# Value-weight storage for the per-head output products at the tail of the MLA attention pipeline

A Trainium2 kernel in raw Bass, reviewed for correctness before it was run.

## The reference

~~~python
import math
import jax
import jax.numpy as jnp
from jax import lax
import numpy as np
D_MODEL = 1024
BATCH = 1
SEQ = 1024
DEPTH = 2
GRID_W = 64
CTX_LEN = 256
N_MIXERS = 2
MIXER_MLA = 0
MIXER_CONV = 1
N_A = (DEPTH + 1) // 2
N_B = DEPTH // 2
MLA_HEADS = 8
Q_LORA = 384
KV_LORA = 128
NOPE_DIM = 128
ROPE_DIM = 64
V_DIM = 128
QK_DIM = NOPE_DIM + ROPE_DIM
ROPE_THETA = 10000.0
Q_BLOCK = 128
CONV_WIDTH = 31
FFN_DIM = 2816
FFN_CONV_WIDTH = 3
EPS = 1e-6
kernel_name = "hybrid_mla_conformer_dit_block"
def rmsnorm(x, g):
    xf = x.astype(jnp.float32)
    y = xf * lax.rsqrt(jnp.mean(xf * xf, axis=-1, keepdims=True) + EPS)
    return y.astype(x.dtype) * g
def layernorm(x, g, b):
    xf = x.astype(jnp.float32)
    mu = jnp.mean(xf, axis=-1, keepdims=True)
    var = jnp.mean(jnp.square(xf - mu), axis=-1, keepdims=True)
    y = (xf - mu) * lax.rsqrt(var + EPS)
    return y.astype(x.dtype) * g + b
def modulate(h, shift, scale):
    return h * (1 + scale) + shift
def depthwise_conv(x, w):
    k, ch = w.shape
    pad = (k - 1) // 2
    return lax.conv_general_dilated(
        x, w[:, None, :].astype(x.dtype), window_strides=(1,), padding=[(pad, pad)],
        dimension_numbers=("NWC", "WIO", "NWC"), feature_group_count=ch)
def rope_tables(seq_len):
    rows = seq_len // GRID_W
    row = jnp.repeat(jnp.arange(rows, dtype=jnp.float32), GRID_W)
    col = jnp.tile(jnp.arange(GRID_W, dtype=jnp.float32), rows)
    n = ROPE_DIM // 4
    inv = ROPE_THETA ** (-jnp.arange(n, dtype=jnp.float32) / n)
    ang_r = row[:, None] * inv
    ang_c = col[:, None] * inv
    ang = jnp.concatenate([ang_r, ang_r, ang_c, ang_c], axis=-1)
    return jnp.cos(ang), jnp.sin(ang)
def apply_rope_2d(x, cos, sin):
    xf = x.astype(jnp.float32)
    xs = xf.reshape(xf.shape[:-1] + (2, 2, ROPE_DIM // 4))
    rot = jnp.stack([-xs[..., 1, :], xs[..., 0, :]], axis=-2).reshape(xf.shape)
    out = xf * cos[None, :, None, :] + rot * sin[None, :, None, :]
    return out.astype(x.dtype)
def mla_project(h, w_dqkv, g_q, w_uq, g_kv, w_ukv, cos, sin, with_q):
    b, l, _ = h.shape
    if with_q:
        d = h @ w_dqkv
        cq, dkv = d[..., :Q_LORA], d[..., Q_LORA:]
    else:
        dkv = h @ w_dqkv[:, Q_LORA:]
    ckv, kr = dkv[..., :KV_LORA], dkv[..., KV_LORA:]
    kv = (rmsnorm(ckv, g_kv) @ w_ukv).reshape(b, l, MLA_HEADS, NOPE_DIM + V_DIM)
    k_nope, v = kv[..., :NOPE_DIM], kv[..., NOPE_DIM:]
    kr = kr[:, :, None, :]
    if cos is not None:
        kr = apply_rope_2d(kr, cos, sin)
    k = jnp.concatenate([k_nope, jnp.broadcast_to(kr, (b, l, MLA_HEADS, ROPE_DIM))], axis=-1)
    q = None
    if with_q:
        q = (rmsnorm(cq, g_q) @ w_uq).reshape(b, l, MLA_HEADS, QK_DIM)
        q_nope, q_rope = q[..., :NOPE_DIM], q[..., NOPE_DIM:]
        if cos is not None:
            q_rope = apply_rope_2d(q_rope, cos, sin)
        q = jnp.concatenate([q_nope, q_rope], axis=-1)
    return q, k, v
def mla_mixer(h_lat, h_ctx, w_dqkv, g_q, w_uq, g_kv, w_ukv, w_o, cos, sin, ctx_out):
    b, s, _ = h_lat.shape
    scale = 1.0 / math.sqrt(QK_DIM)
    q_lat, k_lat, v_lat = mla_project(h_lat, w_dqkv, g_q, w_uq, g_kv, w_ukv, cos, sin, True)
    q_ctx, k_ctx, v_ctx = mla_project(h_ctx, w_dqkv, g_q, w_uq, g_kv, w_ukv, None, None, ctx_out)
    k_all = jnp.concatenate([k_ctx, k_lat], axis=1).astype(jnp.float32)
    v_all = jnp.concatenate([v_ctx, v_lat], axis=1).astype(jnp.float32)
    n_blk = s // Q_BLOCK
    qb = q_lat.reshape(b, n_blk, Q_BLOCK, MLA_HEADS, QK_DIM).transpose(1, 0, 2, 3, 4)
    def attend_block(q_blk):
        sc = jnp.einsum("bqhd,bkhd->bhqk", q_blk.astype(jnp.float32), k_all) * scale
        p = jax.nn.softmax(sc, axis=-1)
        return jnp.einsum("bhqk,bkhd->bqhd", p, v_all).astype(q_blk.dtype)
    o = lax.map(attend_block, qb)
    o = o.transpose(1, 0, 2, 3, 4).reshape(b, s, MLA_HEADS * V_DIM)
    y_lat = o @ w_o
    y_ctx = None
    if ctx_out:
        sc = jnp.einsum("bqhd,bkhd->bhqk", q_ctx.astype(jnp.float32),
                        k_ctx.astype(jnp.float32)) * scale
        p = jax.nn.softmax(sc, axis=-1)
        oc = jnp.einsum("bhqk,bkhd->bqhd", p, v_ctx.astype(jnp.float32)).astype(h_ctx.dtype)
        y_ctx = oc.reshape(oc.shape[0], oc.shape[1], MLA_HEADS * V_DIM) @ w_o
    return y_lat, y_ctx
def conformer_conv(h, w_pw1, b_pw1, w_dw, b_dw, g_ln, b_ln, w_pw2, b_pw2):
    u = h @ w_pw1 + b_pw1
    a, g = jnp.split(u, 2, axis=-1)
    u = a * jax.nn.sigmoid(g)
    u = depthwise_conv(u, w_dw) + b_dw
    u = jax.nn.silu(layernorm(u, g_ln, b_ln))
    return u @ w_pw2 + b_pw2
def conv_ffn(h, w_up, w_dw, b_dw, w_down):
    u = depthwise_conv(h @ w_up, w_dw) + b_dw
    gate, val = jnp.split(u, 2, axis=-1)
    return (jax.nn.silu(gate) * val) @ w_down
def setup_inputs(seed: int = 0) -> dict:
    key = jax.random.key(seed)
    ks = iter(jax.random.split(key, 40))
    f32 = jnp.float32
    D = D_MODEL
    def nrm(shape, scale):
        return jax.random.normal(next(ks), shape, f32) * scale
    def gain(shape):
        return 1.0 + nrm(shape, 0.05)
    return {
        "x": nrm((BATCH, SEQ, D), 1.0),
        "c": nrm((BATCH, D), 1.0),
        "ctx": nrm((BATCH, CTX_LEN, D), 1.0),
        "c_ctx": nrm((D,), 1.0),
        "w_mod": nrm((DEPTH, D, 6 * D), 0.5 * D ** -0.5),
        "b_mod": nrm((DEPTH, 6 * D), 0.01),
        "g_pre_mix": gain((DEPTH, D)),
        "g_post_mix": gain((DEPTH, D)),
        "g_pre_ffn": gain((DEPTH, D)),
        "g_post_ffn": gain((DEPTH, D)),
        "mla_w_dqkv": nrm((N_A, D, Q_LORA + KV_LORA + ROPE_DIM), D ** -0.5),
        "mla_g_q": gain((N_A, Q_LORA)),
        "mla_w_uq": nrm((N_A, Q_LORA, MLA_HEADS * QK_DIM), Q_LORA ** -0.5),
        "mla_g_kv": gain((N_A, KV_LORA)),
        "mla_w_ukv": nrm((N_A, KV_LORA, MLA_HEADS * (NOPE_DIM + V_DIM)), KV_LORA ** -0.5),
        "mla_w_o": nrm((N_A, MLA_HEADS * V_DIM, D), (MLA_HEADS * V_DIM) ** -0.5),
        "cv_w_pw1": nrm((N_B, D, 2 * D), D ** -0.5),
        "cv_b_pw1": nrm((N_B, 2 * D), 0.01),
        "cv_w_dw": nrm((N_B, CONV_WIDTH, D), CONV_WIDTH ** -0.5),
        "cv_b_dw": nrm((N_B, D), 0.01),
        "cv_g_ln": gain((N_B, D)),
        "cv_b_ln": nrm((N_B, D), 0.01),
        "cv_w_pw2": nrm((N_B, D, D), D ** -0.5),
        "cv_b_pw2": nrm((N_B, D), 0.01),
        "ffn_w_up": nrm((DEPTH, D, 2 * FFN_DIM), D ** -0.5),
        "ffn_w_dw": nrm((DEPTH, FFN_CONV_WIDTH, 2 * FFN_DIM), FFN_CONV_WIDTH ** -0.5),
        "ffn_b_dw": nrm((DEPTH, 2 * FFN_DIM), 0.01),
        "ffn_w_down": nrm((DEPTH, FFN_DIM, D), FFN_DIM ** -0.5),
    }
def reference(x, c, ctx, c_ctx, w_mod, b_mod, g_pre_mix, g_post_mix, g_pre_ffn, g_post_ffn,
              mla_w_dqkv, mla_g_q, mla_w_uq, mla_g_kv, mla_w_ukv, mla_w_o,
              cv_w_pw1, cv_b_pw1, cv_w_dw, cv_b_dw, cv_g_ln, cv_b_ln, cv_w_pw2, cv_b_pw2,
              ffn_w_up, ffn_w_dw, ffn_b_dw, ffn_w_down):
    seq_len = x.shape[1]
    cos, sin = rope_tables(seq_len)
    x_lat, x_ctx = x, ctx
    for i in range(DEPTH):
        kind = i % N_MIXERS
        j = i // N_MIXERS
        ctx_out = any(l % N_MIXERS == MIXER_MLA for l in range(i + 1, DEPTH))
        need_ctx = ctx_out or kind == MIXER_MLA
        m_lat = jnp.split((jax.nn.silu(c) @ w_mod[i] + b_mod[i])[:, None, :], 6, axis=-1)
        h_lat = modulate(rmsnorm(x_lat, g_pre_mix[i]), m_lat[0], m_lat[1])
        h_ctx, m_ctx = None, None
        if need_ctx:
            m_ctx = jnp.split(jax.nn.silu(c_ctx) @ w_mod[i] + b_mod[i], 6, axis=-1)
            h_ctx = modulate(rmsnorm(x_ctx, g_pre_mix[i]), m_ctx[0], m_ctx[1])
        if kind == MIXER_MLA:
            y_lat, y_ctx = mla_mixer(h_lat, h_ctx, mla_w_dqkv[j], mla_g_q[j], mla_w_uq[j],
                                     mla_g_kv[j], mla_w_ukv[j], mla_w_o[j], cos, sin, ctx_out)
        else:
            conv_args = (cv_w_pw1[j], cv_b_pw1[j], cv_w_dw[j], cv_b_dw[j], cv_g_ln[j],
                         cv_b_ln[j], cv_w_pw2[j], cv_b_pw2[j])
            y_lat = conformer_conv(h_lat, *conv_args)
            y_ctx = conformer_conv(h_ctx, *conv_args) if ctx_out else None
        x_lat = x_lat + m_lat[2] * rmsnorm(y_lat, g_post_mix[i])
        h = modulate(rmsnorm(x_lat, g_pre_ffn[i]), m_lat[3], m_lat[4])
        x_lat = x_lat + m_lat[5] * rmsnorm(
            conv_ffn(h, ffn_w_up[i], ffn_w_dw[i], ffn_b_dw[i], ffn_w_down[i]), g_post_ffn[i])
        if ctx_out:
            x_ctx = x_ctx + m_ctx[2] * rmsnorm(y_ctx, g_post_mix[i])
            hc = modulate(rmsnorm(x_ctx, g_pre_ffn[i]), m_ctx[3], m_ctx[4])
            x_ctx = x_ctx + m_ctx[5] * rmsnorm(
                conv_ffn(hc, ffn_w_up[i], ffn_w_dw[i], ffn_b_dw[i], ffn_w_down[i]), g_post_ffn[i])
    return x_lat
_drawn_inputs = setup_inputs
def setup_inputs(seed=0):
    import zlib
    import numpy as np
    out = dict(_drawn_inputs(seed))
    spreads = {}
    factors = {'g_pre_mix': 3.317,
     'g_post_mix': 2.821,
     'g_post_ffn': 2.79,
     'mla_g_q': 8.0,
     'mla_g_kv': 3.296,
     'cv_b_pw1': 30.586,
     'cv_b_dw': 22.934,
     'cv_g_ln': 3.549,
     'cv_b_ln': 38.613,
     'cv_b_pw2': 28.891,
     'ffn_b_dw': 8.0}
    for name, (base, spread) in spreads.items():
        noise = np.random.default_rng([zlib.crc32(name.encode()), seed]).standard_normal(out[name].shape)
        drawn = base * np.exp(spread * noise) if base else spread * noise
        out[name] = jnp.asarray(drawn.astype(out[name].dtype))
    for name, factor in factors.items():
        out[name] = (out[name] * factor).astype(out[name].dtype)
    return out
~~~

## The kernel before

This version failed with a data race:

~~~text
RaceCondition: Single-core race (core 0)
READ(acts_f32r) without proper synchronization with prior op WRITE(acts_f32r) which is DVE instruction #576, but this READ is only synchronized with DVE instructions through #574.
Prior Instruction I-8015 : DVE TensorTensor wait:S[uv_hi]>=8 out=[dt.float32r@acts_f32r_set+6272:[[16384, 128], [1, 128]]] in=[dt.float32@low_set+13696:[[15872, 128], [1, 128]], dt.float32r@acts_f32r_set+6144:[[16384, 128], [1, 128]]] op=AluOpType.subtract  update:S[uv_lo]++1
Current Instruction I-13337 :  PE Matmult wait:S[o_free]>=14 out=[dt.float32@psum_set+3072:[[4096, 128], [1, 256]]] in=[dt.float32r@high_f32r_set+8192:[[9216, 128], [1, 256]], dt.float32r@acts_f32r_set+6272:[[16384, 128], [1, 128]]] start_tensor_calc=True stop_tensor_calc=False tile_size=(128, 128) tile_position=(0, 0) 
~~~

Parts that the change does not touch are left out, as marked.

~~~python
import math
from contextlib import ExitStack
import concourse.bass as bass
from concourse import mybir
P = 128
D = 1024
L = 1024
CTX = 256
KEYS = L + CTX
CB = D // P
HALF = 512
HEADS = 8
ROPE = 64
GRID_W = 64
NKB = KEYS // P
QLORA_B = 3
TAPS = 31
PAD = TAPS // 2
FB = 22
MAIN = FB - 3
EPS = 1e-6
SCALE = 1.0 / math.sqrt(192.0)
U_DQKV, U_HEAD, U_WO = 0, 5, 13
U_FFN = (21, 111)
U_PW1, U_PW2 = 87, 103
UNITS = 177
M_DQKV, M_WO, M_PW1, M_PW2 = 0, 5, 266, 286
M_FFN = (21, 302)
W_WO, W_PW1, W_PW2 = 13, 248, 264
W_FFN = (21, 272)
V_C, V_CCTX, V_BMOD = 0, 8, 16
V_PREMIX, V_POSTMIX, V_PREFFN, V_POSTFFN = 112, 128, 144, 160
V_GQ, V_GKV, V_BPW1, V_WDW, V_BDW, V_GLN, V_BLN, V_BPW2 = 176, 179, 180, 196, 444, 452, 460, 468
V_FW, V_FB = 476, 740
NV = 828
C_MOD, C_MODX, C_SC, C_EPS, C_MX, C_NM, C_RS, C_RI, C_GV, C_AV, C_AX, C_STD, C_RSTD = (
    0, 96, 112, 128, 129, 137, 145, 153, 161, 169, 177, 185, 195)
C_DSH = 205
C_WS = 209
NC_SMALL = C_WS + 15 * 8
MODS = 6 * CB
N_MOD, N_SCALE, N_SHIFT, N_A, N_B, N_KV, N_Q = 0, 0, 32, 64, 80, 96, 106
HALF_TAPS = TAPS // 2 + 1
PE_TAPS, PE_TAPS_LAST = 10, HALF_TAPS - 1
F_A, F_T, F_RT, F_ACCX, F_RAW, F_SQ, F_ACC, F_MD, F_END = 0, 8192, 10240, 11520, 11776, 13824, 15872, 16896, 19968
F_LATSQ = 5632
R_H, R_W, R_G = 19968, 36352, 44544
R_MOD0, R_KRW = 44544, 50688
R_CQ, R_K0, R_V0, R_V1, R_K1, R_PT, R_CKV, R_KR, R_Q = 19968, 26112, 28672, 31232, 33792, 40448, 44544, 47104, 49664
SPARE, MOD_ACC = 52736, 10240
REGIONS = (("low", 0, 15872), ("set", 15872, 19968), ("acts", 19968, 36352), ("weights", 36352, 44544), ("high", 44544, 53760))
T_1, T_2, T_3 = 15872, 44544, 48640
RING, ACC_Y, ACC_X, DIAG = 8192, 10240, 10752, 11264
X_RES, X_RES_LATE = (15872, 44544), 0
SIG, CONV_SUM, TAP_DIAGS, CONV_U, CONV_ACC = 8192, 10240, 15872, 28160, 31360
NEXT_H = (44544, 19968)
S_1, S_6, S_5, S_7, U_G, U_V, MAIN_T, SUMS = 0, 512, 1024, 1536, 2048, 3072, 4096, 6144
FIRST_T, FIRST_SUMS = 8192, (10240, 10752, 11264, SPARE)
PRODUCTS = (("gate", 0, "a"), ("s2", 1, "b"), ("s1", 2, "c"), ("s3", 3, "b"), ("gate", 4, "a"), ("s4", 5, "c"), ("val", 6, "b"))
BANKS = ({"a": 5, "c": 6, "b": 7}, {"a": 1, "c": 2, "b": 3})
# ... lines 61 to 97 left out
LAND = landings()
# ... lines 99 to 108 left out
def squares():
    order = []
    for b in range(4):
        order += [(b, 0, "y", k) for k in range(CB)]
        if b % 2 == 0:
            order += [(b, int(c == "y"), c, k) for c, k in HALF1_ORDER]
        else:
            order += [(b, 0, "x", k) for k in range(CB)] * (b == 1)
# ... lines 117 to 145 left out
SQ_INDEX, SQ_FREED, SQ_SUMS, STAT_BEFORE = squares()
T_BASE = {key: CB * n for n, key in enumerate([(0, 0), (0, 1), (1, 0), (1, 1), ("ln", 0), ("ln", 1), (2, 0), (2, 1)])}
# ... lines 148 to 163 left out
def build(nc, xT, ctxT, units, modw, vecs, ident_d, fold_d, cs_d, outT):
    F32, F32R = mybir.dt.float32, mybir.dt.float32r
    ALU, ACT, AX = mybir.AluOpType, mybir.ActivationFunctionType, mybir.AxisListType
    MUL, ADD, SUB = ALU.mult, ALU.add, ALU.subtract
    xs_d = nc.dram_tensor("residual", (CB, P, L), F32, kind="Internal").ap()
    os_d = nc.dram_tensor("heads_out", (HEADS, P, L), F32, kind="Internal").ap()
    g_d = nc.dram_tensor("gated", (FB, P, L), F32, kind="Internal").ap()
    with ExitStack() as ctx:
        F, R = {}, {}
        for name, at, end in REGIONS:
            if at:
                with nc.sbuf_tensor(f"{name}_f32r", [P, end - at], F32R) as R[at]:
                    pass
            F[at] = ctx.enter_context(nc.sbuf_tensor(name, [P, end - at], F32))
        V = ctx.enter_context(nc.sbuf_tensor("vectors", [P, NV], F32))
        S = ctx.enter_context(nc.sbuf_tensor("small", [P, NC_SMALL], F32))
        ones = ctx.enter_context(nc.sbuf_tensor("ones", [P, P], F32))
        ident = ctx.enter_context(nc.sbuf_tensor("ident", [P, P], F32))
        PS = ctx.enter_context(nc.psum_tensor("psum", [P, 8 * HALF], F32))
        def sem(name):
            return ctx.enter_context(nc.semaphore(name))
# ... lines 185 to 246 left out
        def w(slot, part, at=0, n=L):
            base = R_W + slot * 2 * L if not isinstance(slot, int) or slot < 4 else R_KRW
            return r(base + part * L + at, n)
        def sq(n):
# ... lines 251 to 257 left out
        RT_POST, RT_PRE, STAT = bank(1), bank(7), 3
        RT, RTX, RTKV = PS[:, 4 * HALF:6 * HALF], bank(6, CTX), PS[:, 2 * HALF:2 * HALF + KEYS]
        CQ, CKV, KRT = [f(F_A + k * L) for k in range(3)], f(3072, KEYS), f(4352, KEYS)
        ROWS = f(F_RT)
# ... lines 262 to 269 left out
        ODD_SUM = bank(2)
# ... lines 271 to 302 left out
        def T_raw(t, k):
            return A_half(k if t % 2 else k + 4, int(t in (2, 3)))
        def g_at(j, part):
            if j < 4:
# ... lines 307 to 320 left out
        FOLD = f(F_ACCX, P)
        CS, ROPET, OST = f(F_SQ), [f(F_SQ + L + i * HALF, HALF) for i in range(2)], [f(F_ACC + i * HALF, HALF) for i in range(2)]
        UO, UE, UV = [[f(CONV_U + (3 * s + n) * (HALF + 16), HALF + 16) for s in range(2)] for n in range(3)]
        TAP_E, TAP_O, TAP_V = [[f(CONV_ACC + (3 * s + n) * (HALF + 8), HALF + 1 if n == 0 else HALF) for s in range(2)] for n in range(3)]
        EVEN_2 = f(CONV_ACC + 4 * (HALF + 8), HALF + 1)
        KS = [R_K0, R_K1]
        CT, CT_PS = R_V1, PS[:, 3 * HALF:3 * HALF + KEYS]
        def Pt(n, s):
            return f(F_A + ((n % 2) * 4 + s) * KEYS, KEYS)
        def wait(engine, s, value):
            if not isinstance(value, int) or value > 0:
                engine.wait_ge(s, value)
        KP = [(0, HALF), (HALF, HALF), (2 * HALF, CTX)]
        PIECES = [("q", 0, HALF), ("qr", 0, HALF), ("k", *KP[0]), ("k", *KP[2]), ("k", *KP[1]),
                  ("o", 0, HALF), ("q", HALF, HALF), ("qr", HALF, HALF), ("o", 0, CTX), ("o", CTX, CTX)]
        HI_COUNT = (1, 2, 3, 4, 5, 5, 6, 7)
        PIECES_AT = [[6], [7], [8, 9], []], [[0], [1, 2], [3, 4], [5]]
        TURNS = [[0, 1], [2, 3, 4], [5, 6], [7, 8, 9]]
        WEIGHS = [[7, 8, 9], [0, 1], [2, 3, 4], [5, 6]]
        def piece_at(kind, head, start, n, part):
            base = KS[head % 2] if kind == "k" else {"q": R_Q, "qr": R_Q + 2 * L}[kind]
            return r(base + part * (KEYS if kind == "k" else L) + start, n)
        def value_w(slot, part, n):
            return r(R_K0 + part * P, P) if isinstance(n, int) and n >= 2 * HEADS - 2 else w(slot, part, 7 * P, P)
        def weighed_at(part, start=0, n=HALF):
            return r(SPARE + part * HALF + start, n)
        def active(p, n, scored, weighed):
            return weighed if PIECES[p][0] == "o" else scored and not (isinstance(n, int) and n == 2 * HEADS - 1)
        def counts(n, p):
            steps = {(-1, 4): 2, (0, 7): 3, (1, 4): 2, (2 * HEADS - 2, 9): 6, (2 * HEADS - 1, 5): 3, (2 * HEADS, 9): 6}
            return steps.get((n, p), 1) if isinstance(n, int) else 1
        def out_head(par, i):
            return 2 * i + (par - 2) // 2
        def piece_bank(i, width, first=False):
            return bank(1 + i if first and i in (2, 3) else 6 + i % 2, width)
        FIRST_ORDER = ((0,), (1, 2, 3), (4,))
        def head_of(par, i):
# ... lines 358 to 369 left out
        def _(sp):
# ... lines 371 to 411 left out
            def load_down(layer, turn, j, gated):
                d = dn_item(turn, j) + int(gated)
                if d < 8:
                    sp.wait_ge(w_lo, W_FFN[layer] + 6 + 7 * (MAIN - 2 + d // 4) + 6 + d // 2 % 2)
# ... lines 416 to 440 left out
            def ffn(layer, b):
# ... lines 442 to 445 left out
                for p in range(MAIN):
# ... lines 447 to 449 left out
                    else:
                        for j in (0, 1) if p == MAIN - 2 else (2, 3):
                            load_down(layer, 0, j, False)
                            load_down(layer, 0, j, True)
                    store_g(layer, p + 2)
                for turn in range(4):
                    for j in range(FB):
# ... lines 457 to 459 left out
                        if turn % 2 == 0:
                            load_down(layer, turn, j, True)
                        if turn == 0 and j == 7:
                            store_g(layer, FB - 1)
# ... lines 464 to 531 left out
        def _(pool):
# ... lines 533 to 571 left out
            def mixer(b):
                for k in range(CB):
                    add_square(b, 0, "y", k)
                for c, k in HALF1_ORDER:
                    add_square(b, int(c == "y"), c, k)
                for k in range(CB):
                    add_square(b, 1, "x", k)
# ... lines 579 to 636 left out
        def _(act):
# ... lines 638 to 656 left out
            def square_full(n, src):
                wait(act, sq_used, n - 2 if n < CB else n - 3)
                act.activation(sq(n), src, ACT.Square).then_inc(sq_ready, 1)
            def std(at, width, n, sums, b=7):
                act.wait_ge(sums_out, sums)
                act.activation(S[:, C_STD:C_STD + n], bank(b, n, at), ACT.Sqrt, scale=1.0 / width,
                               bias=S[:, C_EPS:C_EPS + 1]).then_inc(std_ready, 1)
            def h_parts(src, dst, shift):
# ... lines 665 to 725 left out
            def piece_hi(head, par, i, first=False):
                kind, start, width = PIECES[i]
                if kind == "qr":
                    act.wait_ge(fold_done, 2 * head + (start // HALF + 1))
                else:
                    act.wait_ge(pj_done, 10 * head + (i + 1))
                src = piece_bank(i, width, first)
                copy(piece_at(kind, par, start, width, 0), src).then_inc(pj_hi, 1)
            def head_unit(head, c, i, n):
                if not isinstance(n, int) or n < 2 * HEADS - 2:
                    next_unit(head, c, i)
                act.wait_ge(pj_done, 10 * head + 6)
                copy(value_w(c % 2, 0, n), raw(c % 2)[:, 7 * P:]).then_inc(uv_hi, 1)
            def next_unit(head, c, i):
                act.wait_ge(raw_in[(c + 1) % 2], 16 * i + raw_count(U_HEAD + c + 1))
                if isinstance(head, int) and head == 0:
                    act.wait_ge(mm_done, M_DQKV + 2)
                else:
# ... lines 744 to 755 left out
            def out_copy(n, par, i):
                act.wait_ge(pt_free, NKB * n + (4 + NKB))
                act.wait_ge(pj_done, 10 * (2 * i + par // 2) + (6 if par % 2 == 0 else 10))
                copy(weighed_at(0), bank(5)).then_inc(w_sum_hi, 1)
            def step(n, par, i, scored=True, turned=True, weighed=True):
                if isinstance(n, int) and n == 2 * HEADS:
                    for k in range(5):
                        heads_back(k)
                    split(U_WO)
                    split(U_WO + 1)
                for s in range(4):
# ... lines 767 to 778 left out
                    for p in PIECES_AT[par % 2][s]:
                        if PIECES[p][0] != "o" and active(p, n, scored, weighed):
                            piece_hi(head, c, p)
                    if isinstance(n, int) and n == 0 and s == 0:
                        act.wait_ge(ct_done, 1)
                        copy(r(CT, KEYS), CT_PS).then_inc(ct_hi, 1)
                    if scored and s == 1 and par % 2 == 0:
                        head_unit(head, c, i, n)
                    if isinstance(n, int) and n == 2 * HEADS:
                        head_hi(s)
                if isinstance(n, int) and n == 2 * HEADS:
                    for k in (5, 6):
                        heads_back(k)
# ... lines 792 to 795 left out
            def head_hi(k):
                act.wait_ge(blk_in[k], 16)
                copy(h(k, 0), A(k)).then_inc(h_hi, 1)
            piece_hi(0, 0, 0, True)
            act.wait_ge(kr_folded, 1)
            copy(r(R_KR, CTX), bank(5, CTX)).then_inc(lat_hi, 1)
            act.wait_ge(kr_folded, 2)
            copy(r(R_KR + CTX), pair(0)).then_inc(lat_hi, 1)
            for q in (2, 3, 1, 4):
                piece_hi(0, 0, q, True)
            for trips in half_steps(step):
                with act.Fori(0, trips) as i:
# ... lines 808 to 894 left out
            def ffn(layer, b):
# ... lines 896 to 922 left out
                def op_hi(p, i):
# ... lines 924 to 928 left out
                    else:
                        n = int(what[1])
                        act.wait_ge(s_new, 4 * (m0 + p) + n)
                        src = f(FIRST_SUMS[n - 1] if p == 0 else SUMS + (n - 1) * HALF, HALF)
# ... lines 933 to 1126 left out
        def _(dve):
# ... lines 1128 to 1241 left out
            def turn_rotary(head, i):
                kind, start, width = PIECES[i]
                if kind == "qr":
                    dve.wait_ge(pj_done, 10 * head + (i + 1))
                    dve.tensor_tensor(ROPET[start // HALF], bank(6 + i % 2), CS[:, start:start + HALF], MUL).then_inc(pj_t, 1)
            def piece_lo(head, par, i, first=None, n=-1):
                kind, start, width = PIECES[i]
                if kind == "o":
                    dve.wait_ge(pj_done, 10 * head + (i + 1))
                    half = int(i == 5)
                    dve.wait_ge(o_stored[half], 16 * head - 16 * half)
                    dve.tensor_copy(OST[half][:, start:start + width], piece_bank(i, width)).then_inc(pj_free, counts(n, i))
                    return
                dve.wait_ge(pj_hi, 7 * head + (HI_COUNT[i] if first is None else first + 1))
                if kind == "qr":
                    below = piece_at(kind, par, start, width, 0)[ROPE:]
                    dve.tensor_tensor(below, bank(6 + i % 2)[ROPE:], below, SUB).then_inc(pj_free, counts(n, i))
                else:
                    dve.tensor_tensor(piece_at(kind, par, start, width, 1), piece_bank(i, width, first is not None),
                                      piece_at(kind, par, start, width, 0), SUB).then_inc(pj_free, counts(n, i))
            def head_unit(head, c, n):
                other = (c + 1) % 2
                if not isinstance(n, int) or n < 2 * HEADS - 2:
                    dve.wait_ge(w_hi, U_HEAD + 2 + head)
                    dve.tensor_tensor(w(other, 1, 0, 7 * P), raw(other)[:, 0:7 * P], w(other, 0, 0, 7 * P), SUB).then_inc(w_lo, 1)
                dve.wait_ge(uv_hi, head + 1)
                dve.tensor_tensor(value_w(c % 2, 1, n), raw(c % 2)[:, 7 * P:], value_w(c % 2, 0, n), SUB).then_inc(uv_lo, 1)
            def maxes(n, par, s):
                c = (par % 2) * 4 + s
# ... lines 1271 to 1287 left out
            def head_lo(k):
                dve.wait_ge(h_hi, n_h[0] + k + 1)
                dve.tensor_tensor(h(k, 1), A(k), h(k, 0), SUB).then_inc(h_lo, 1)
            def step(n, par, i, scored=True, turned=True, weighed=True):
                for s in range(4):
                    if isinstance(n, int) and n == 2 * HEADS:
                        if s == 0:
                            split(U_WO)
# ... lines 1296 to 1318 left out
                    if s == 0 and weighed:
                        dve.wait_ge(w_sum_hi, n - 1)
                        dve.tensor_tensor(weighed_at(1), bank(5), weighed_at(0), SUB).then_inc(o_free, 1)
                    for p in PIECES_AT[par % 2][s]:
                        if active(p, n, scored, weighed):
                            piece_lo(head, c, p, n=n)
                    if isinstance(n, int) and n == 0 and s == 0:
                        dve.wait_ge(ct_hi, 1)
                        dve.tensor_tensor(r(CT + KEYS, KEYS), CT_PS, r(CT, KEYS), SUB).then_inc(ct_lo, 1)
# ... lines 1328 to 1421 left out
            def ffn(layer, b, post, g_pre=None):
# ... lines 1423 to 1446 left out
                def op_lo(p, i):
# ... lines 1448 to 1450 left out
                    else:
                        n = int(what[1])
                        src = f(FIRST_SUMS[n - 1] if p == 0 else SUMS + (n - 1) * HALF, HALF)
                    dve.wait_ge(w_hi, w0 + 6 + 7 * p + i + 1)
# ... lines 1455 to 1681 left out
        def _(pe):
            n_h, n_diag, n_stat, n_rt, n_mm = [0], [0], [0], [0], [M_WO]
            def three(out, w_parts, x_parts, first, last, continued=False):
                (wh, wl), (xh, xl) = w_parts, x_parts
                pe.matmul(out, wl, xh, start=first, stop=False, skip_group_check=continued)
                pe.matmul(out, wh, xl, start=False, stop=False, skip_group_check=continued)
                return pe.matmul(out, wh, xh, start=False, stop=last, skip_group_check=continued)
            def spin(n, b):
                for _ in range(n):
                    pe.matmul(bank(b, P), ones[:, :], ones[:, :], start=True, stop=True)
            def col_sums(src, at, first, last, n=CB, b=7):
                for c in range(n):
                    mm = pe.matmul(bank(b, 1, at + c), f(src + c * P, P), ones[:, 0:1],
                                   start=first and c == 0, stop=last and c == n - 1)
                return mm
            def spread(n=CB, src=F_RT, b=4):
                at = 0
                for width in ([n // 2 * P] * 2 if n >= CB else [n * P]):
                    n_diag[0] += 1
                    pe.wait_ge(diag_ready, n_diag[0])
                    end = at + width
                    while at < end:
                        step = min(end, (at // HALF + 1) * HALF) - at
                        mm = pe.matmul(bank(b, step, at), ones[:, :], f(src + at, step), start=True, stop=True)
                        at += step
                    mm.then_inc(rt_out, 1)
            def mod_sums(acc, b=7, at=N_MOD):
                for c in range(CB):
                    mm = pe.matmul(bank(b, 1, at + c), acc[:, c * P:(c + 1) * P], ones[:, 0:1], start=True, stop=True)
                return mm
            def up_block(u, m, slot, par, k, halves=(0, 1)):
                if k == 0 and halves[0] == 0:
                    pe.wait_ge(w_lo, u + 1)
                    if not isinstance(m, int) or m >= 2:
                        pe.wait_ge(mm_free, m - 1)
                for half in halves:
                    mm = three(pair(par)[:, half * HALF:(half + 1) * HALF], [w(slot, p, k * P, P) for p in range(2)],
                               [h(k, p, half) for p in range(2)], k == 0, k == CB - 1)
                return mm
            def up(u, m, slot, par):
                for k in range(CB):
                    mm = up_block(u, m, slot, par, k)
                mm.then_inc(mm_done, 1)
            def first_two(u, m):
                for k in range(CB + 2):
                    if k == 6:
                        pe.wait_ge(ctx_added, 1)
                        col_sums(F_ACCX, N_B, True, True, CTX // P).then_inc(sums_out, 1)
                    if k == 8:
                        spread(CTX // P, F_RT + L, 6)
                    if k < CB:
                        pe.wait_ge(h_lo, n_h[0] + k + 1)
                        mm = up_block(u, m, slot_of(u), m % 2, k)
                        if k == CB - 1:
                            mm.then_inc(mm_done, 1)
                    if k >= 2:
                        mm = up_block(u + 1, m + 1, slot_of(u + 1), (m + 1) % 2, k - 2)
                mm.then_inc(mm_done, 1)
                n_h[0] += CB
            pe.wait_ge(const_set, 3)
            pe.sem_inc(pt_free, 4)
            pe.sem_inc(tp_lo, 2)
            pe.sem_inc(o_free, 1)
            for s in range(2):
                pe.sem_inc(o_stored[s], 16)
            pe.wait_ge(silu_c, 2)
            pe.wait_ge(small_in, 32)
            spin(16, 5)
            for k in range(CB):
                pe.wait_ge(scale_in[k // 2], 16)
                for half in range(2):
                    mm = pe.matmul(PS[0:2, half * HALF:(half + 1) * HALF], S[:, C_SC + 2 * k:C_SC + 2 * k + 2],
                                   scale_w(k)[:, half * HALF:(half + 1) * HALF], start=k == 0, stop=k == CB - 1)
            mm.then_inc(rows_done, 1)
            pe.wait_ge(row_out, 2)
            for c in range(CB):
                mm = pe.transpose(bank(6, 2, N_SCALE + 2 * c), ROWS[0:2, c * P:(c + 1) * P], ident[0:2, 0:2])
            mm.then_inc(cols_out, 1)
            spin(14, 5)
            for k in range(CB):
                if k == 2:
                    pe.wait_ge(sq_used, CB - 1)
                    col_sums(F_ACC, N_A, True, True).then_inc(sums_out, 1)
                pe.wait_ge(shift_in[k], 16)
                for half in range(2):
                    mm = pe.matmul(PS[0:2, half * HALF:(half + 1) * HALF], S[:, C_SC + 2 * k:C_SC + 2 * k + 2],
                                   shift_w(k)[:, half * HALF:(half + 1) * HALF], start=k == 0, stop=k == CB - 1)
                if k == 3:
                    spread(src=F_ACC)
            mm.then_inc(rows_done, 1)
            pe.wait_ge(row_out, 4)
            for c in range(CB):
                mm = pe.transpose(bank(6, 2, N_SHIFT + 2 * c), ROWS[0:2, c * P:(c + 1) * P], ident[0:2, 0:2])
            mm.then_inc(mod_mm, 1)
            first_two(U_DQKV, M_DQKV)
            up(2, 2, 2, 0)
            pe.wait_ge(h_lo, 2 * CB)
            pe.wait_ge(w_lo, 5)
            n_h[0] += CB
            for n in range(2):
                for k in range(CB):
                    mm = three(bank(6, CTX, n * CTX), [w(3 + n, p, k * P, P) for p in range(2)],
                               [hx(k, p) for p in range(2)], k == 0, k == CB - 1)
                mm.then_inc(mmx_done, 1)
            pe.wait_ge(sq_used, CB + 1)
            col_sums(F_ACC, N_Q, True, True).then_inc(sums_out, 1)
            for k in range(CB):
                mm = up_block(3, 3, 3, 1, k)
                if k == 3:
                    spread(src=F_SQ + L)
            mm.then_inc(mm_done, 1)
            for k in range(CB):
                up_block(4, 4, 4, 0, k).then_inc(mm_done if k == CB - 1 else h_used, 1)
                if k == 1:
                    pe.wait_ge(kv_sq, 1)
                    col_sums(F_T, N_KV, True, True, NKB).then_inc(sums_out, 1)
                if k == 4:
                    spread(NKB, b=2)
            def key_fold():
                pe.wait_ge(table_in, 32)
                pe.wait_ge(latent_in, 2)
                pe.wait_ge(lat_scaled, QLORA_B)
                pe.matmul(bank(5, CTX), FOLD[0:ROPE, :], KRT[0:ROPE, 0:CTX], start=True, stop=True).then_inc(kr_folded, 1)
                pe.wait_ge(kr_turned, 1)
                for half in range(2):
                    mm = pe.matmul(bank(half), FOLD, KRT[:, CTX + half * HALF:CTX + (half + 1) * HALF], start=True, stop=True)
                mm.then_inc(kr_folded, 1)
            def piece(head, par, i, mods=None, first=False, outs=None, n=-1):
                slot = par % 2
                kind, start, width = PIECES[i]
                if i == 0:
                    pe.wait_ge(w_lo, head + (U_HEAD + 1))
                if first and i == 4:
                    pe.wait_ge(pj_free, 1)
                elif not first:
                    pe.wait_ge(pj_free, 10 * head + (i - 1))
                if mods is not None:
                    pe.wait_ge(mod_out, mods)
                out = piece_bank(i, width, first)
                if kind == "o":
                    back, done = outs
                    if start == 0:
                        pe.wait_ge(uv_lo, back + 1)
                        pe.wait_ge(o_free, done)
                    mm = three(out, [value_w((par - 1 - int(i == 5)) % 2, p, n) for p in range(2)], [weighed_at(p, start, width) for p in range(2)], True, True)
                elif kind == "k":
                    if isinstance(head, int) and head == 0 and i == 2:
                        pe.wait_ge(lat_lo, QLORA_B + 1)
                    mm = three(out, [w(slot, p, 6 * P, P) for p in range(2)],
                               [r(R_CKV + p * KEYS + start, width) for p in range(2)], True, True)
                else:
                    for kb in range(QLORA_B):
                        if i == 0 and isinstance(head, int) and head == 0:
                            pe.wait_ge(lat_lo, kb + 1)
                        mm = three(out, [w(slot, p, (2 * kb + (kind == "qr")) * P, P) for p in range(2)],
                                   [r(R_CQ + (p * QLORA_B + kb) * L + start, width) for p in range(2)],
                                   kb == 0, kb == QLORA_B - 1)
                mm.then_inc(pj_done, counts(n, i))
            def fold(head, i):
                kind, start, width = PIECES[i]
                if kind == "qr":
                    if i == 1 and isinstance(head, int) and head == 0:
                        pe.wait_ge(table_in, 32)
                    pe.wait_ge(pj_t, 2 * head + (start // HALF + 1))
                    pe.matmul(bank(6 + i % 2), FOLD, ROPET[start // HALF], start=True, stop=True).then_inc(fold_done, 1)
            def scores(n, par, s, head):
                if s == 0:
                    pe.wait_ge(pj_free, 10 * head + (8 if par % 2 else 5))
                if s or not (isinstance(n, int) and n == 0):
                    pe.wait_ge(s_free, 4 * n + s)
                else:
                    pe.wait_ge(lat_lo, QLORA_B + 3)
                q = (par % 2) * HALF + s * P
                for at, width in KP:
                    three(PS[:, at:at + width], [r(R_Q + p * L + q, P) for p in range(2)],
                          [r(KS[(par // 2) % 2] + p * KEYS + at, width) for p in range(2)], True, False)
                    pe.matmul(PS[:, at:at + width], r(R_Q + 2 * L + q, P), r(R_KR + KEYS + at, width), start=False, stop=False)
                    mm = pe.matmul(PS[:, at:at + width], r(R_Q + 2 * L + q, P), r(R_KR + at, width), start=False, stop=True)
                mm.then_inc(s_done, 1)
            def turn(n, par, kb):
                kbn = NKB * par + kb
                if kb == 0:
                    pe.wait_ge(p_ready, 4 * n + 4)
                pe.wait_ge(tp_lo, NKB * n + (kb + 1))
                for s in range(4):
                    mm = pe.transpose(bank(3 + kbn % 2, P, s * P), Pt(par, s)[:, kb * P:(kb + 1) * P], ident[:, :])
                mm.then_inc(tp_done, 1)
            def weigh(n, par, kb, head):
                kbn = NKB * par + kb
                pe.wait_ge(tp_lo, NKB * n + (kb + 3))
                if kb == 0:
                    pe.wait_ge(o_free, n + 1)
                    if isinstance(n, int) and n == 0:
                        pe.wait_ge(ct_lo, 1)
                pt = R_PT + (kbn % 4) * L
                mm = three(bank(5), [r(CT + p * KEYS + kb * P, P) for p in range(2)], [r(pt + p * HALF, HALF) for p in range(2)],
                           kb == 0, kb == NKB - 1)
                mm.then_inc(pt_free, 1)
            def step(n, par, i, scored=True, turned=True, weighed=True):
                for s in range(4):
                    turns = list(TURNS[s]) if turned else []
                    mods = {2: 2 * i + 3, 4: 2 * i + 4}.get(par) if s < 2 and scored else None
                    if scored:
                        scores(n, par, s, 2 * i + par // 2)
                        if isinstance(n, int) and n == 0 and s == 0:
                            for kb in range(NKB):
                                mm = pe.transpose(CT_PS[:, kb * P:(kb + 1) * P], CKV[:, kb * P:(kb + 1) * P], ident[:, :])
                            mm.then_inc(ct_done, 1)
                        if s == 0 and par == 2:
                            pe.wait_ge(pj_free, 20 * i + 16)
                            pe.wait_ge(mod_acc, 3 * i + 1)
                            mod_sums(mod_acc_at(0)).then_inc(mod_mm, 1)
                        if s == 0 and par == 4:
                            pe.wait_ge(pj_free, 20 * i + 26)
                            pe.wait_ge(mod_acc, 3 * i + 3)
                            mod_sums(mod_acc_at(1)).then_inc(mod_mm, 1)
                            mod_sums(mod_acc_at(2), at=N_MOD + CB).then_inc(mod_mm, 1)
                    if turns:
                        turn(n - 1, par - 1, turns.pop(0))
                    head, c = head_of(par, i)
                    pieces = [p for p in PIECES_AT[par % 2][s] if active(p, n, scored, weighed)]
                    outs = (out_head(par, i), n)
                    for p in pieces:
                        if PIECES[p][0] == "qr":
                            piece(head, c, p, mods if p % 2 else None, n=n)
                    back = 2 if s == 0 else 1
                    if weighed if s == 0 else turned:
                        for kb in WEIGHS[s]:
                            weigh(n - back, par - back, kb, 2 * i + (par - back) // 2)
                    if turns:
                        turn(n - 1, par - 1, turns.pop(0))
                    for p in pieces:
                        if PIECES[p][0] != "qr":
                            piece(head, c, p, mods if p % 2 else None, outs=outs, n=n)
                    if turns:
                        turn(n - 1, par - 1, turns.pop(0))
                    for p in pieces:
                        fold(head, p)
            for p in FIRST_ORDER:
                for q in p:
                    piece(0, 0, q, 2 if q == 1 else None, True)
                    if q == 0:
                        key_fold()
                for q in p:
                    fold(0, q)
            for trips in half_steps(step):
                with pe.Fori(0, trips) as i:
                    for q in range(2, 6):
                        step(4 * i + q, q, i)
            def stat_cols(b, half, c):
                n_stat[0] += 1
                at = 8 * (n_stat[0] % 2)
                pe.wait_ge(sq_added, SQ_SUMS[b, half, c])
                acc = f(ACC_Y if c == "y" else ACC_X, HALF)
                tiles = [acc] + [ring(SQ_INDEX[b, half, c, k]) for k in range(CB) if alone(b, half, c, k)]
                for n, tile in enumerate(tiles):
                    if n:
                        pe.wait_ge(sq_new, SQ_INDEX[b, half, c, CB - len(tiles) + n] + 1)
                    for q in range(4):
                        mm = pe.matmul(bank(STAT, 1, at + q), tile[:, q * P:(q + 1) * P], ones[:, 0:1], start=n + q == 0,
                                       stop=n + 1 == len(tiles) and q == 3)
                mm.then_inc(stat_sums, 1)
            def stat_spread(out, src=DIAG):
                n_rt[0] += 1
                pe.wait_ge(stat_diag, n_rt[0])
                pe.matmul(out, ones[:, :], f(src, HALF), start=True, stop=True).then_inc(stat_rt, 1)
            def group_done(mm):
                n_mm[0] += 1
                return mm.then_inc(mm_done, 1)
            def unit_block(out, at, k, xs):
                return three(out, unit(at)[k], xs, k == 0, k == CB - 1)
            def halves(half):
                return lambda k: [h(k, p, half) for p in range(2)]
            def next_halves(half):
                return lambda k: [next_h(k, p, half) for p in range(2)]
# ... lines 1957 to 2031 left out
            def ffn(layer, b):
# ... lines 2033 to 2045 left out
                for p in range(MAIN):
                    m, bk = m0 + p, BANKS[p % 2]
                    for i, (_, _, which) in enumerate(PRODUCTS):
# ... lines 2049 to 2065 left out
                        for k in range(4):
                            mm = three(bank(bk[which]), half_unit(op_slot(p, i))[k], operands[i][k], start and k == 0, k == 3, True)
                        group_done(mm)
                def down(turn, j, c):
                    i = FB * turn + j
                    if c == 0:
                        pe.wait_ge(w_lo, w0 + 139 + i + 1)
                        if turn % 2 == 0:
                            pe.wait_ge(g_lo, 2 * FB * layer + FB * (turn // 2) + j + 1)
                    return three(bank(2 * c + turn % 2), half_unit(dn_slot(i))[c], [g_at(j, p) for p in range(2)], j == 0, j == FB - 1)
                for turn in range(4):
                    assert n_mm[0] == dn_at(layer, turn)
# ... lines 2078 to 2161 left out
            for half in range(2):
                pe.matmul(mean(half), ones[:, :], f(CONV_SUM + half * HALF, HALF), start=True, stop=False)
            pe.wait_ge(conv_free, CB)
            for half in range(2):
                pe.matmul(mean(half), ones[:, :], A_half(CB - 1, half), start=False, stop=True).then_inc(mean_out, 1)
            spin(6, 5)
            for j in range(4):
# ... lines 2169 to 2177 left out
def rope_tables(np):
# ... lines 2179 to 2184 left out
    sign = np.tile(np.repeat(np.array([-1.0, 1.0], np.float32), quarter), 2)[:, None]
# ... lines 2186 to 2216 left out
def kernel(**inputs):
# ... lines 2218 to 2222 left out
    arrays = {
# ... lines 2224 to 2229 left out
        "fold": np.tile(np.eye(ROPE, dtype=np.float32), (2, 2)),
# ... lines 2231 to 2233 left out
    args = [nc.dram_tensor(n, a.shape, mybir.dt.float32, kind="ExternalInput").ap() for n, a in arrays.items()]
    out = nc.dram_tensor("out_t", (CB, P, L), mybir.dt.float32, kind="ExternalOutput").ap()
# ... lines 2236 to 2239 left out
~~~

## The change

The value weights of the last head are kept in the freed key buffer at `R_K0`, so the weight slots can take the first `w_o` units while attention drains. The output product of step `n` serves the half-step `n - 2`, so it now picks its value weights by the step in which that head's weights were split. Heads 0 to 6 are read from their weight slot, and only head 7 is read from `R_K0`.

~~~diff
--- before.py
+++ after.py
@@ -1822,9 +1822,9 @@
                     back, done = outs
                     if start == 0:
                         pe.wait_ge(uv_lo, back + 1)
                         pe.wait_ge(o_free, done)
-                    mm = three(out, [value_w((par - 1 - int(i == 5)) % 2, p, n) for p in range(2)], [weighed_at(p, start, width) for p in range(2)], True, True)
+                    mm = three(out, [value_w((par - 1 - int(i == 5)) % 2, p, n - 2) for p in range(2)], [weighed_at(p, start, width) for p in range(2)], True, True)
                 elif kind == "k":
                     if isinstance(head, int) and head == 0 and i == 2:
                         pe.wait_ge(lat_lo, QLORA_B + 1)
                     mm = three(out, [w(slot, p, 6 * P, P) for p in range(2)],
~~~

## The check

The check is the build for the chip, then a run in the instruction-level simulator with its race detector on. The run must end, and the outputs must be finite and agree with the reference within bounds. The ways it can end:

A. it passes
B. a data race: two accesses to the same memory (SBUF, PSUM or DRAM) that nothing orders, a PSUM bank conflict among them
C. a semaphore race: a wait that different increments can meet, or an increment or clear that is not ordered with a wait and can change what the wait sees
D. deadlock or hang: instructions wait on each other for ever, whether the build finds the cycle, the simulator stops, or the run times out
E. NaN or inf turns up in an output or on the way
F. wrong values: finite, but they differ from the reference by more than the check allows
G. a read of memory that was never written or still holds another tile's data, or an access out of bounds
H. the build refuses the kernel: no space, an operand or instruction that the hardware rules do not allow, or a check of the builder such as low-precision accumulation
I. the chip stops the program with an error

## The review, before the run

**Which address each output product reads.** The writers are ACT and DVE `head_unit`, called at even steps with that step's `n`. Head h is split at n = 2h, so `value_w(c % 2, 0, n)` goes to a weight slot for n = 0..12 and to `R_K0` only at n = 14 (head 7).

The reader at step n serves head (n-2)//2, because `weigh` finishes half-step n-2 at s = 0 and `out_head` gives the same head. With `n - 2` passed:
- n = 14 gives 12 and n = 15 gives 13, so both read the weight slot (head 6).
- n = 16 gives 14 and n = 17 gives 15, so both read `R_K0` (head 7).

This matches the writers exactly. The reported read was at `o_free>=14`, acts+6272 = `R_K0+P`, which is head 6's product reading head 7's store. That read is gone.

**Slot parity.** This assumes the hidden `head_of` gives c = 1, 2, 2, 3 for par = 2..5. Then `(par - 1 - int(i == 5)) % 2` is 0, 0, 1, 1, matching out heads 2i, 2i, 2i+1, 2i+1. Head 6 was written with c = 2, slot 0; n = 14 and 15 read slot 0. Safe.

**Read after write.** `pe.wait_ge(uv_lo, back + 1)` asks for 7 at n = 14 and 15, and for 8 at n = 16 and 17. DVE increments `uv_lo` once per head, after `uv_hi`. The second part of a split product (i = 9) follows i = 8 on PE. Safe.

**Reuse of `R_K0`.** Head 6's scores read K0 at n = 12 and 13. ACT waits `pj_done >= 10*7+6 = 76`, reached by piece 5 of n = 13, which PE issues after the last scores of that step. The Trainium skill's TensorE page states that matmuls finish in program order. Head 7's keys go to `R_K1`, and step 15 projects no further keys. Safe.

**Reuse of slot 0, newly read at n = 14 and 15.** No head unit is split into a weight slot after n = 12, since `next_unit` is skipped at 14 and head 7's values go to `R_K0`. The next writer is `split(U_WO)` at n = 16.
- DVE has already run `piece_lo` for piece 5 of n = 15, which waits `pj_done >= 86`.
- ACT runs `heads_back(0..4)` first. If A(k) lies at `F_A + k*L`, that overwrites `Pt(0, s)` and must wait for turn 9 of step 15. `TURNS[3]` puts turn 9 behind the output piece on PE. The waits are in hidden lines, but the order is natural.

**Counts.** `pj_done` after each step:
- n = 13: 76.
- n = 14: 77, 78, 79, 85.
- n = 15: 88.
- n = 16: 89, 95.
- n = 17: 96.

PE's `pj_free` waits are 84 for piece 5 of n = 15, 87 and 88 at n = 16, and 94 at n = 17. All are reachable, and each covers the previous user of bank 6 or 7. The change touches no increment, so there is no new hang or semaphore race.

**Loop form.** For a symbolic n, `n - 2` stays symbolic, so `isinstance` still selects the slot. `weigh(n - back, ...)` already does such arithmetic. The operand keeps its shape [128, 128] and dtype float32r, and its bytes are written before use.

**Least trusted place.** Head 7's store at 26112..26368 must survive to s = 3 of n = 17, while ACT runs `head_hi(0..3)` in step 16 into the region that starts at `R_H` = 19968. The body of `h` is hidden.
- If the layout is part-major, h(0..3, 0) covers 19968..24064 and misses the store. The first hit is h(6, 0), written later.
- If it is block-major, h(3, 0) starts at 26112 exactly and would collide.

`R_V0` has no visible use, yet the author chose `R_K0`. That fits the part-major layout, where `R_V0` would lie under h(0, 1), h(1, 1) and h(2, 1). It still leaves h(6, 0) needing to be ordered behind step 17's product. The earlier run stopped at step 14, so this stretch is unproven.

**Numerics.** The three-product split is the same as before, and head 6 now gets its own weights.

Chances: A 0.68, B 0.19, C 0.02, D 0.03, E 0.01, F 0.05, G 0.01, H 0.01, I 0.00

Forecast: A

## The result

The version passed the check. It also gave the right result on a Trainium2 chip.

## Why

The failed run pins the fault to one operand, and the change moves only the address of that operand.

**What the race message shows.** Offset 6144 in the "acts" region, which starts at 19968, is 26112, so `R_K0`. The DVE write at 6272 is `R_K0 + P`, the low part of a value-weight store. It waits for `S[uv_hi]>=8`, and `dve.wait_ge(uv_hi, head + 1)` makes that head 7, split at n = 14.

The matmul waits for `o_free>=14`, and `pe.wait_ge(o_free, done)` is given `n`, so it belongs to step 14. It writes 256 columns at PSUM offset 3072, which is bank 6. That is piece 8, the first part of the output product.

With par = 2 and i = 3, `out_head` gives head 6. The product therefore waited for `uv_lo` to reach 7, which covers heads 0 to 6. But `value_w` saw n = 14 and sent it to the store of head 7, whose `uv_lo` increment is the eighth. The wait was right for head 6 and the address was wrong.

**Writer and reader now agree.** `head_unit` calls `value_w` with the step that splits the head, 2h. The product of head h runs at steps 2h + 2 and 2h + 3. Passing `n - 2` gives 2h and 2h + 1, and both fall on the same side of the test `n >= 2 * HEADS - 2`.
- n = 14 and 15 become 12 and 13: weight slot, head 6.
- n = 16 and 17 become 14 and 15: `R_K0`, head 7, as before.

Earlier steps read a slot either way, and a symbolic `n` still does. Only steps 14 and 15 changed.

**Data ready.** `pe.wait_ge(uv_lo, back + 1)` asks for 7 at steps 14 and 15, and for 8 at 16 and 17. DVE reaches its subtraction only after ACT's copy, by the `uv_hi` wait, so `uv_lo` covers both parts. Piece 9 has no `uv_lo` or `o_free` wait of its own but follows piece 8 in PE's queue.

**`R_K0` free for head 7.** ACT waits with `act.wait_ge(pj_done, 10 * head + 6)`, which is 76 for head 7. Counting `counts`, 76 is reached by piece 5 of step 13. PE issues that piece after the last scores of head 6, which are the last reads of keys in `R_K0`.

**The slot still holds head 6.** `next_unit` is skipped from step 14, and head 7's values go to `R_K0`. The slots are next taken by `split(U_WO)` in step 16. DVE comes there after `piece_lo` for piece 5 of step 15. If `head_of` gives head 8 there, its wait is 86, while `pj_done` stands at 85 until that piece adds 3.

**Small slips, not run.** With `n - 1`, step 15 would pass 14 and head 6's second half would read head 7's weights. With `n - 2` in the writers as well, head 7 would be stored in a slot while its product read `R_K0`.

**Not settled by the lines.** The waits on which ACT's side of the slot's reuse rests, and the layout of `h`, are left out. That `R_K0` survives the `head_hi` copies until step 17 rests on the clean run, not on a line that can be quoted.

## On a chip

A simulator pass alone leaves open whether the chip's own timing and float32r arithmetic give the same answer. For this version the stated right result on a Trainium2 chip answers that for what was run; no skill page settles it, and the result does not say how many chip runs were made.

## The review in hindsight

The forecast was right. The deciding step was the table under "Which address each output product reads": "n = 14 gives 12 and n = 15 gives 13, so both read the weight slot (head 6)", set beside the writers' "Head h is split at n = 2h". It also decoded the earlier failure as head 6's product reading head 7's store, which fixes the cause.

It stated half of one useful conclusion, that slot 0 is "newly read at n = 14 and 15". Set beside the old rule, the table also shows that steps 16 and 17 read `R_K0` exactly as before the change, so the edit adds only the slot reads of steps 14 and 15.

One argument was weak: "R_V0 has no visible use, yet the author chose R_K0" is offered as a sign of the layout of `h`. That is a guess about lines left out, and the review did mark the place as unproven.

## What to carry to other kernels

When a buffer's address depends on a step index, evaluate the address function at the writer and at each reader for the steps around the switch. In a software pipeline the reader can run steps later, so the index it passes must select the same place as the index of the step that stored the data. Check that the semaphore count in the wait and the address name the same item: here the wait asked for head 6 while the address named head 7's store.
